# A change to a kernel

A Trainium2 kernel in raw Bass. Each change is traced through the code before it is run; then its result is given, and at the end why.

## The inputs

From the reference program:

~~~python
D_MODEL = 1024
BATCH = 1
SEQ = 1024
DEPTH = 2
GRID_W = 64
D_GROUP = 256
N_GROUPS = 4
D_MIX = N_GROUPS * D_GROUP
HEAD_DIM = 64
CONV_A_WIDTH = 31
CONV_B_WIDTH = 3
SWA_Q_HEADS = D_GROUP // HEAD_DIM
SWA_KV_HEADS = 2
SWA_WINDOW = 128
SWA_BLOCK = 128
NA_HEADS = D_GROUP // HEAD_DIM
NA_KH_MAX = 8
NA_KW = 16
ROPE_THETA = 10000.0
EPS = 1e-6
NEG_INF = -1e30
SPLIT_SIZES = (
    D_GROUP, D_GROUP, D_GROUP,
    D_GROUP, D_GROUP, D_GROUP, D_GROUP,
    SWA_Q_HEADS * HEAD_DIM, SWA_KV_HEADS * HEAD_DIM,
    SWA_KV_HEADS * HEAD_DIM, D_GROUP,
    NA_HEADS * HEAD_DIM, NA_HEADS * HEAD_DIM,
    NA_HEADS * HEAD_DIM, D_GROUP,
)
D_IN = sum(SPLIT_SIZES)
RET_HEADS = 4
RET_QK_DIM = 64
RET_V_DIM = 128
RET_CHUNK = 128
DIFF_HEADS = 4
DIFF_HEAD_DIM = 64
DIFF_V_DIM = 2 * DIFF_HEAD_DIM
Q_BLOCK = 128
FFN_HIDDEN = ((int(math.ceil(8 * D_MODEL / 3)) + 255) // 256) * 256
NORM_EPS = 1e-6
RET_Q_W = RET_HEADS * RET_QK_DIM
RET_V_W = RET_HEADS * RET_V_DIM
def setup_inputs(seed=0):
    out = dict(first_inputs(seed))
    for name, value in second_inputs(seed + 1).items():
        if name != "x":
            out[name + "_2"] = value
    return out
def setup_inputs(seed=0):
    import zlib
    import numpy as np
    out = dict(_drawn_inputs(seed))
    spreads = {}
    factors = {'conv_a_b': 2.81,
     'ln_a_b': 5.202,
     'swa_sink': 8.0,
     'na_rpb': 5.578,
     'ret_norm_2': 5.15,
     'diff_norm_2': 3.987,
     'ffn_norm_2': 2.963,
     'final_norm_2': 2.85}
    for name, (base, spread) in spreads.items():
        noise = np.random.default_rng([zlib.crc32(name.encode()), seed]).standard_normal(out[name].shape)
        drawn = base * np.exp(spread * noise) if base else spread * noise
        out[name] = __import__('jax').numpy.asarray(drawn.astype(out[name].dtype))
    for name, factor in factors.items():
        out[name] = (out[name] * factor).astype(out[name].dtype)
    return out
~~~

## The kernel

This version passes the check below. Parts that the changes do not touch are left out, as marked.

~~~python
from contextlib import ExitStack
import numpy as np
import concourse.bass as bass
from concourse import mybir
F32 = mybir.dt.float32
F32R = mybir.dt.float32r
I32 = mybir.dt.int32
ALU = mybir.AluOpType
ACT = mybir.ActivationFunctionType
P = 128
S = 1024
HALF = 512
D = 1024
KC = D // P
NB = S // P
# ... lines 16 to 18 left out
HD = 64
# ... lines 20 to 24 left out
GRID_W, KH, KW = 64, 8, 16
ROWS = S // GRID_W
ND = 2 * KH - 1
SKEW = 2 * GRID_W
BEFORE = (28, 24)
# ... lines 30 to 36 left out
C_CAW, C_CAB, C_LNG, C_LNB, C_CBW, C_SINK, C_POST = 8, 70, 72, 74, 76, 82, 86
# ... lines 38 to 47 left out
def tiles_of_round(kind, n):
    if kind == "gqa":
        return range(max(0, n - 1), min(NB, n + 2))
    if kind == "na":
        if 2 <= n <= NB - 3:
            return range(n - 2, n + 3)
        return range(0, 4) if n < 2 else range(NB - 4, NB)
    return range(0, n + 1)
def groups_of(tiles):
    tiles = list(tiles)
# ... lines 58 to 62 left out
def attention_counts(kind):
    groups = sum(4 * len(groups_of(tiles_of_round(kind, n))) for n in range(NB))
# ... lines 65 to 73 left out
def products_done(stack, i):
    first = BEFORE[stack]
# ... lines 76 to 82 left out
def heads_step(kind, n):
    return 4 * n + (9 if kind == "dif" else 7)
# ... lines 85 to 88 left out
    def __init__(self, handle, per, before=0, between=0):
        self.handle, self.per, self.before, self.between = handle, per, before, between
    def at(self, stack, l, n):
        base = self.before + (DEPTH * self.per[0] + self.between if stack else 0)
        return l * self.per[stack] + (base + n)
# ... lines 94 to 99 left out
        self.engine, self.handle, self.n = engine, handle, 0
# ... lines 101 to 114 left out
RING = ((8, 9, 10, 11, 16, 17, 18), (0, 1, 3, 5, 2, 4, 6))
W_HI = {"A22": (0, 0), "A11": (0, 1), "A12": (1, 0), "S1": (2, 0), "S3": (2, 1), "S2": (3, 0), "S4": (3, 1)}
W_LO = {"A22": (4, 0), "A11": (4, 1), "A12": (1, 1), "S1": (5, 0), "S3": (5, 1), "S2": (6, 0), "S4": (6, 1)}
G_SLOT, T_SLOT, U_SLOTS = 48, 49, (51, 52)
# ... lines 119 to 141 left out
def half_of(tile, slots, i):
    return tile[:, slots[i // 2], i % 2 * HALF:(i % 2 + 1) * HALF]
def build(nc, x_in, w_in, w_ffn, par_in, lam_in, rpb_in, c_ident, c_rope, c_gqa, c_na, c_ret, c_alibi, out):
    ctx = ExitStack()
    with ctx:
# ... lines 147 to 161 left out
        st = sb("st", [P, SLOTS, S])
        rfac = sb("rfac", [P, S])
        half = sb("half", [P, HALF])
# ... lines 165 to 182 left out
        bias_rows = nc.dram_tensor("bias_rows", (DEPTH, P, 4 * ND, GRID_W), F32, kind="Internal").ap()
# ... lines 184 to 188 left out
        esink, ssq, comb, factor = (small[:, 72 + 4 * i:76 + 4 * i] for i in range(4))
        prior = small[:, 88:96]
        token_factor = small[:, 104:112]
        ps = ctx.enter_context(nc.psum_tensor("ps", [P, 8, HALF], F32))
        sems = {}
        def signal(name, one=0, two=0, before=0, between=0):
            s = Signal(ctx.enter_context(nc.semaphore(name)), (one, two), before, between)
            sems[name] = s
            return s
# ... lines 198 to 258 left out
        ag, an, ad = (attention_counts(k) for k in ("gqa", "na", "dif"))
        both = {k: ag[k] + an[k] for k in ag}
        scored = signal("scored", both["pieces"], ad["pieces"])
        biased = signal("biased", both["pieces"], ad["pieces"])
        expd = signal("expd", both["maps"], ad["maps"])
        mixed = signal("mixed", 0, ad["units"])
        turned = signal("turned", both["groups"], ad["groups"])
        turned_out = signal("turned_out", both["groups"], ad["groups"])
        weighted = signal("weighted", both["rounds"], ad["rounds"])
        sink_ready = signal("sink_ready", ag["rounds"])
        sink_exp = signal("sink_exp", ag["rounds"])
        raw_heads = signal("raw_heads", 0, ad["rounds"])
        head_sq = signal("head_sq", 0, ad["rounds"])
# ... lines 272 to 277 stand in the diff
        r_decayed = signal("r_decayed", 0, NB)
        r_summed = signal("r_summed", 0, NB)
        r_squared = signal("r_squared", 0, NB)
        r_state = signal("r_state", 0, NB - 1)
        r_headed = signal("r_headed", 0, NB)
        r_back = signal("r_back", 0, NB)
# ... lines 284 to 303 left out
        ACC, DIAG, DIAG_LN, SQ = 22, 21, 16, (18, 19)
        ACC_X, DIAG_X, FAC_X = 11, 14, 15
        def flat(tensor, first, count):
            return tensor[:, first:first + count, :].rearrange("p a n -> p (a n)")
        def exp_buffer(kind, m):
# ... lines 309 to 311 left out
            if kind == "na":
                return space_hi[:, m % 4, :]
            return space_hi[:, m % 8, :] if m % 8 < 4 else st[:, m % 4, :]
        def exp_buffers(kind):
            return 8 if kind == "dif" else 4
        def turned_buffer(kind, g):
# ... lines 318 to 324 stand in the diff
        def head_buffer(kind, n):
            if kind == "gqa":
                return half[:, (n % 2) * 2 * P:(n % 2 + 1) * 2 * P]
            if kind == "dif":
                return rfac[:, (n % 2) * HALF:(n % 2 + 1) * HALF]
            return st[:, 10, (n % 2) * HALF:(n % 2 + 1) * HALF]
# ... lines 331 to 340 left out
        def split_index(kind, n):
            return {"gqa": 1, "na": 1 + NB + 2}[kind] + n + 1
        def rv(n, t):
            return st[:, 14 + n // 2, (n % 2) * HALF + t * P:(n % 2) * HALF + (t + 1) * P]
        def state_of(n):
            return st[:, (22, 9)[n % 2], HALF:S]
# ... lines 347 to 350 left out
        def ring(tile, p, place):
            slot, h = place
            return tile[:, RING[p % 2][slot], h * HALF:(h + 1) * HALF]
# ... lines 354 to 361 left out
        def _(sp):
            def load(pair, first):
                for j in range(2):
                    if first and j:
                        sp.wait_ge(x_in_sem[3].handle, 16)
                    if not first:
# ... lines 368 to 387 left out
            for l in range(DEPTH):
# ... lines 389 to 391 left out
                for i, c in enumerate(LAST_ORDER):
# ... lines 393 to 432 left out
        def _(pool):
            def split(stack, l, pair, free=None, heads=False):
                block0 = l * W_BLOCKS[stack] + pair * 2 + (DEPTH * W_BLOCKS[0] if stack else 0)
                for j in range(2):
                    pool.wait_ge(raw_in[j].handle, block0 * 8 + 16)
                    if free:
                        pool.wait_ge(done.handle, free[j])
                    for h in range(2):
                        if heads and j:
                            pool.wait_ge(mixed.handle, mixed.at(stack, l, LATE_SPLIT + h))
                        cols = slice(h * HALF, (h + 1) * HALF)
                        pool.tensor_tensor(w_hi[:, j, cols], w_raw[:, j, cols], ones[:, 0:1].broadcast_to([P, HALF]),
# ... lines 445 to 449 left out
            def run(stack, l, first, end, rate, skip=False, heads=False):
                if not skip:
                    split(stack, l, first, [done.at(stack, l, products_done(stack, 2 * first + j - 2)) for j in range(2)],
                          heads)
                with pool.Fori(first + 1, end) as pair:
                    at = products_done(stack, 2 * first) - 2 * first * rate
                    split(stack, l, pair, [pair * (2 * rate) + done.at(stack, l, at + (j - 2) * rate) for j in range(2)])
            def part(l, b, h, count, read=None):
                j, cols = b % 2, slice(h * HALF, (h + 1) * HALF)
# ... lines 459 to 465 left out
                pool.tensor_tensor(w_hi[:, j, cols], w_raw[:, j, cols], ones[:, 0:1].broadcast_to([P, HALF]),
# ... lines 467 to 470 left out
            def around_values(l, n, r):
# ... lines 472 to 474 left out
                pool.tensor_tensor(w_hi[:, 0, :], w_raw[:, 0, :], ones[:, 0:1].broadcast_to([P, KC * P]),
# ... lines 476 to 485 left out
            def sums(l, p):
# ... lines 487 to 499 left out
                pool.tensor_tensor(s24[:, 0:HALF], s13[:, 0:HALF], a11, ALU.add).then_inc(pair_sum.handle, 1)
                pool.wait_ge(pair_sum.handle, count(2))
                pool.tensor_tensor(s24[:, HALF:S], s24[:, 0:HALF], a12, ALU.add).then_inc(pair_sum.handle, 1)
# ... lines 503 to 529 left out
            for stack in range(2):
                first, half_end = BEFORE[stack] // 2, (BEFORE[stack] + KC) // 2
                for l in range(DEPTH):
# ... lines 533 to 538 left out
                    else:
                        run(stack, l, 0, first, 1, skip=(l == 0))
                        run(stack, l, first, half_end, 2)
# ... lines 542 to 560 left out
        def _(pe):
            def product(stack, l, n, hi, lo, chunks=KC, k0=0, before_chunk=None, between=(), after_output=False,
                        read=None, reads=(), ready=(), free=None, bank=None):
# ... lines 564 to 571 left out
                pe.wait_ge(taken.handle, taken.at(stack, l, n - 1 if free is None else free))
                i, at = 0, [(2 * b + 1) * 3 * chunks // max(1, len(between)) // 2 for b in range(len(between))]
                for k in range(chunks):
# ... lines 575 to 579 left out
                    for w, parts in ((w_hi, (hi, lo)), (w_lo, (hi,))):
                        for part in parts:
# ... lines 582 to 585 left out
                            for h in range(2):
                                last = pe.matmul(ps[:, (2 * j if bank is None else bank) + h, :], w[:, w_slot, (w_k + k) * P:(w_k + k + 1) * P],
                                                 part[:, k0 + k, h * HALF:(h + 1) * HALF],
# ... lines 589 to 598 left out
            def values(l, n, bank, ready, free, read=(), between=()):
                i, at = 0, [(2 * b + 1) * KC * NB // max(1, len(between)) // 2 for b in range(len(between))]
                for k in range(KC):
# ... lines 602 to 604 left out
                    for b in range(NB):
                        if k == 0 and b % 4 == 0:
                            free(b // 4)
# ... lines 608 to 611 left out
                        tokens = slice(b * P, (b + 1) * P)
# ... lines 613 to 632 left out
            def last_product(n, hi, lo, chunks):
# ... lines 634 to 637 left out
                for h in range(2):
                    for k in range(chunks):
                        if h and k == chunks - 2:
                            rows_of_half(0)
                        for w, part in ((w_hi, hi), (w_hi, lo), (w_lo, hi)):
                            last = pe.matmul(ps[:, 2 + h, :], w[:, w_slot, k * P:(k + 1) * P],
                                             part[:, k, h * HALF:(h + 1) * HALF],
# ... lines 645 to 647 left out
            def spread(wait, diag=DIAG, to=(5, 6), half_wait=None):
# ... lines 649 to 651 left out
                for slot in (diag, DIAG_REST[diag]):
                    for h in range(2):
                        last = pe.matmul(ps[:, to[h], :], ones_r[:, :], st_r[:, slot, h * HALF:(h + 1) * HALF],
# ... lines 655 to 664 left out
            def attention(stack, l, kind, p0, g0, r0, value, width):
                maps = 2 if kind == "dif" else 1
                units = [(n, t) for n in range(NB) for t in range(4)]
                state = {"p": 0, "g": 0, "free": None, "back": None}
                where = {}
                def scores(u, i):
                    n, t = units[u]
                    if kind == "dif":
                        for piece in pieces_of(tiles_of_round(kind, n))[i:i + 1]:
                            cols = slice(piece[0] * P, (piece[-1] + 1) * P)
                            for j in range(2):
                                p, rows = state["p"], slice(HD * j, HD * (j + 1))
                                if p == 2:
                                    pe.wait_ge(taken.handle, taken.at(stack, l, 26))
                                if p >= 4:
                                    pe.wait_ge(biased.handle, biased.at(stack, l, p0 + p - 3))
                                pe.matmul(ps[:, dif_bank(p), 0:len(piece) * P], st[rows, 4 + t, n * P:(n + 1) * P],
                                          st[rows, 18 + t, cols], start=True, stop=True).then_inc(scored.handle, 1)
                                state["p"] += 1
# ... lines 684 to 697 stand in the diff
                        for q, k in ((q_hi, k_hi), (q_lo, k_hi), (q_hi, k_lo)):
                            for j in range(2):
                                rows = slice(HD * j, HD * (j + 1))
                                last = pe.matmul(ps[:, 4 + j, 0:len(piece) * P], q[rows, c, :], k[rows, cols],
                                                 start=(q is q_hi and k is k_hi), stop=(k is k_lo))
                                if k is k_lo:
                                    last.then_inc(scored.handle, 1)
                        state["p"] += 2
                def bank_6_free():
                    if state["free"]:
                        ready, count = state["free"]
                        pe.wait_ge(ready.handle, ready.at(stack, l, count))
                def turn(u, i):
                    n, t = units[u]
                    tiles = tiles_of_round(kind, n)
                    groups = groups_of(tiles)
                    if i >= len(groups):
                        return
                    g = state["g"]
                    if i == 0:
                        if kind == "dif":
                            pe.wait_ge(mixed.handle, mixed.at(stack, l, u + 1))
                        else:
                            pe.wait_ge(expd.handle, expd.at(stack, l, (0 if kind == "gqa" else ag["maps"]) + u + 1))
                    bank_6_free()
                    e = exp_buffer(kind, maps * u)
                    for b, kt in enumerate(groups[i]):
                        c = (kt - tiles[0]) * P
                        last = pe.transpose(ps[:, 6, b * P:(b + 1) * P], e[:, c:c + P], ident)
                    last.then_inc(turned.handle, 1)
                    state["free"] = (turned_out, g0 + g + 1)
                    where.setdefault(u, []).append((g, groups[i]))
                    state["g"] += 1
                def weigh(u):
# ... lines 732 to 739 stand in the diff
                            last = pe.matmul(ps[:, 7, t * width:(t + 1) * width],
# ... lines 741 to 746 stand in the diff
                    if kind == "dif":
                        bank_6_free()
                        state["free"] = (mixed_out, r0 + n + 1)
                    else:
                        pe.wait_ge(biased.handle, biased.at(stack, l, p0 + state["p"]))
                        state["back"] = r0 + n + 1
                    for c in range(4 * width // P):
                        last = pe.transpose(ps[:, 6 if kind == "dif" else 4, c * P:(c + 1) * P],
                                            head_buffer(kind, n)[:, c * P:(c + 1) * P], ident)
                    last.then_inc(back.handle, 1)
                def step(u):
                    if 3 <= u < len(units) + 3:
                        turn(u - 3, 0)
                    if u < len(units) and kind == "dif":
                        scores(u, 0)
# ... lines 762 to 776 stand in the diff
                def evacuated(n):
                    pe.wait_ge(taken.handle, taken.at(0, l, n))
                block_of(0, before_chunk=chunk_wait(0, l, -8))
                def sums():
                    pe.wait_ge(acc_ready.handle, acc_ready.at(0, l, 0))
                    row_sums(st[:, ACC, :])
# ... lines 783 to 793 left out
                steps = attention(0, l, "gqa", 0, 0, 0,
                                  lambda t, kt: st[:, 18, kt * P + HD * (t % 2):kt * P + HD * (t % 2 + 1)], HD)
                block_of(8)
                for n in range(9, 19):
                    block_of(n, between=share("gqa", steps, n - 9))
# ... lines 799 to 801 left out
                for h in range(2):
                    for c in range(2):
                        last = pe.matmul(ps[:, 4 + h, :], ones[:, :], st[:, 12 + c, h * HALF:(h + 1) * HALF],
# ... lines 805 to 810 left out
                pe.wait_ge(mixed_out.handle, mixed_out.at(0, l, NB))
# ... lines 812 to 823 left out
                steps = attention(0, l, "na", ag["pieces"], ag["groups"], NB,
                                  lambda t, kt: st[:, 21 + kt // 4, (kt % 4) * 256 + t * HD:(kt % 4) * 256 + (t + 1) * HD],
                                  HD)
                for n in range(30, 35):
                    block_of(n, chunks=4, between=share("na", steps, n - 30))
# ... lines 829 to 832 left out
            for l in range(DEPTH):
# ... lines 834 to 839 left out
                if l == 0:
                    product(1, 0, 0, in_hi, in_lo, before_chunk=chunk_wait(1, 0, -8), between=[None, None, None, sums])
                    product(1, 0, 1, in_hi, in_lo,
                            between=[None, None, None, lambda: spread(diag_ready.mid(1), to=(4, 5))])
                    product(1, 0, 2, in_hi, in_lo,
                            between=[None, lambda: spread(diag_ready.at(1, 0, 1), DIAG_X, to=(6, 7))])
# ... lines 846 to 858 left out
                product(1, l, 12, in_hi, in_lo, ready=((0, w_part, 4), (4, w_split, 13)), free=10)
                def r_scores(n):
# ... lines 861 to 867 left out
                    for t in range(4):
                        b = HD * (t % 2)
                        last = pe.matmul(ps[:, 4 + t % 2, (t // 2) * P:(t // 2 + 1) * P], st[b:b + HD, 12 + t // 2, n * P:(n + 1) * P],
                                         st[b:b + HD, 10 + t // 2, n * P:(n + 1) * P], start=True, stop=True)
                    last.then_inc(r_scored.handle, 1)
                def r_sums(n):
# ... lines 874 to 884 left out
                    if n < NB - 1:
                        for t in range(4):
                            b = HD * (t % 2)
                            last = pe.matmul(ps[b:b + HD, 5, 256 + (t // 2) * P:256 + (t // 2 + 1) * P],
                                             st[:, 22, t * HD:(t + 1) * HD], rv(n, t), start=True, stop=True)
# ... lines 890 to 897 left out
                for n in range(NB):
                    if n >= 1:
                        product(1, l, 12 + n, in_hi, in_lo, between=[lambda: r_sums(n - 1)], free=10 if n == 1 else None,
# ... lines 901 to 911 left out
                product(1, l, 24, in_hi, in_lo, chunks=4, before_chunk=chunk_wait(1, l, 0), ready=((0, w_part, 9),), free=22, bank=2)
                product(1, l, 25, in_hi, in_lo, chunks=4, free=22, bank=0)
                pe.wait_ge(taken.handle, taken.at(1, l, 24))
                steps = attention(1, l, "dif", 0, 0, 0,
                                  lambda t, kt: st[:, 10 + kt // 2, (kt % 2) * HALF + t * P:(kt % 2) * HALF + (t + 1) * P], P)
                for n in range(26, 30):
                    first, *rest = share("dif", steps, n - 26)
                    if n > 26:
                        first()
                    product(1, l, n, in_hi, in_lo, chunks=4, between=rest if n > 26 else [first] + rest, free=25 if n == 26 else n, bank=2)
                pe.wait_ge(biased.handle, biased.at(1, l, ad["pieces"]))
                product(1, l, 30, in_hi, in_lo, chunks=4, between=share("dif", steps, 4))
# ... lines 924 to 927 left out
                def pair(p):
                    d, a = banks(p)
                    b, c = gate_banks(p)
                    to = {"P1": a, "P5": 4 if p else 7, "P6": a, "P2": b, "P7": a, "P3": c, "P4": d}
# ... lines 932 to 958 left out
                    if p == 0:
                        spread(diag_ready.at(1, l, 2), to=(4, 5), half_wait=half_diag.at(1, l, 1))
# ... lines 961 to 964 left out
                for group in FFN_GROUPS:
                    parts = (Slots(hid_hi.tile, hid_hi.slots[chunk0:]), Slots(hid_lo.tile, hid_lo.slots[chunk0:]))
                    product(1, l, n, *parts, chunks=group, before_chunk=chunk_wait(1, l, chunk0, hid_lo_ready))
# ... lines 968 to 982 left out
        def _(act):
# ... lines 984 to 988 left out
            def squares(c, scale=1.0, bank=None, turn=None):
                to = st[:, ACC, :] if c == 0 else flat(ps, bank, 2) if bank else st[:, SQ[turn % 2], :]
                act.activation(to, xt[:, c, :], ACT.Square, scale=scale).then_inc(squared.handle, 1)
# ... lines 992 to 1006 left out
            def take_factor(wait, slot=None, of=slice(5, 7)):
                act.wait_ge(spread_ready.handle, wait)
                to = rfac[:, :] if slot is None else st[:, slot, :]
                act.activation(to, ps[:, of, :], ACT.Copy).then_inc(fac_ready.handle, 1)
# ... lines 1011 to 1021 left out
            def key_hi(stack, l, kind, c):
                source, hi, _ = key_parts(kind, c)
                act.activation(hi, source, ACT.Copy).then_inc(qk_hi.handle, 1)
            def query_hi(stack, l, kind, n, p0=0):
                if n >= 2:
                    act.wait_ge(scored.handle, scored.at(stack, l, p0 + pieces_before(kind, n - 1)))
                source, hi, _ = query_parts(kind, n)
                act.activation(hi, source, ACT.Copy).then_inc(qk_hi.handle, 1)
            def attention(stack, l, kind, p0, g0, r0):
                maps = 2 if kind == "dif" else 1
                units = [(n, t) for n in range(NB) for t in range(4)]
                state = {"g": 0, "p": 0}
                def exps(u, between=None):
                    n, t = units[u]
                    tiles = tiles_of_round(kind, n)
                    if maps == 2 or t % 2 == 0:
                        state["p"] += 2 * len(pieces_of(tiles))
                    for j in range(maps):
# ... lines 1040 to 1043 left out
                        act.wait_ge(biased.handle, biased.at(stack, l, p0 + state["p"] - (1 - lane)))
# ... lines 1045 to 1051 left out
                def groups(u, i):
                    n, t = units[u]
                    for group in groups_of(tiles_of_round(kind, n))[i:i + 1]:
                        g = state["g"]
                        act.wait_ge(turned.handle, turned.at(stack, l, g0 + g + 1))
                        w = len(group) * P
                        act.activation(turned_buffer(kind, g)[:, 0:w], ps[:, 6, 0:w], ACT.Copy
                                       ).then_inc(turned_out.handle, 1)
                        state["g"] += 1
                def head_squares(n):
                    act.wait_ge(weighted.handle, weighted.at(stack, l, r0 + n + 1))
                    if n >= 2:
                        act.wait_ge(headed.handle, headed.at(stack, l, r0 + n - 1))
                    raw = raw_buffer(n)
                    act.activation(raw, ps[:, 7, :], ACT.Copy).then_inc(raw_heads.handle, 1)
                    act.wait_ge(raw_heads.handle, raw_heads.at(stack, l, n + 1))
# ... lines 1068 to 1071 left out
                def step(u):
                    if 3 <= u < len(units) + 3:
                        groups(u - 3, 0)
                    for n in range(NB):
                        if kind == "dif" and u == heads_step(kind, n) + 2:
                            act.wait_ge(back.handle, back.at(stack, l, n + 1))
                            act.activation(st[:, 4:8, n * P:(n + 1) * P], ps[:, 6, :].rearrange("p (c q) -> p c q", c=4),
                                           ACT.Identity, scale=cur[:, C_DN:C_DN + 1]).then_inc(mixed_out.handle, 1)
# ... lines 1080 to 1109 left out
            act.dma_start(st[:, 6, 0:DEPTH * 4 * HD], lam_in).then_inc(lam_sem.handle, 16)
            for l in range(DEPTH):
# ... lines 1112 to 1115 left out
                for i, slot in enumerate((19, 20, 17)):
                    act.wait_ge(taken.handle, taken.at(0, l, i + 1))
                    for a in range(4):
                        to = 32 * (a ^ 1)
                        act.dma_start(st[to:to + 32, i, :], st[32 * a:32 * a + 32, slot, :]).then_inc(swapped[i].handle, 16)
# ... lines 1121 to 1136 left out
                steps = attention(0, l, "gqa", 0, 0, 0)
# ... lines 1138 to 1145 left out
                act.wait_ge(scored.handle, scored.at(0, l, ag["pieces"]))
# ... lines 1147 to 1149 left out
                rows = bias_rows[l]
                for to, of in ((rows[0:64], raw), (rows[64:128, 1:4 * ND], raw[:, 0:4 * ND - 1]),
                               (rows[64:128, 0:1], raw[:, 0:1])):
                    act.dma_start(to, of[:, :, 0:GRID_W]).then_inc(rows_in.handle, 16)
# ... lines 1154 to 1184 left out
                act.wait_ge(mixed_out.handle, mixed_out.at(0, l, 2 * NB))
# ... lines 1186 to 1188 left out
            for l in range(DEPTH):
# ... lines 1190 to 1214 left out
                act.wait_ge(mixed_out.handle, mixed_out.at(1, l, NB))
# ... lines 1216 to 1235 left out
                def pair_rounded(p, i):
# ... lines 1237 to 1254 left out
                    to = sl_r[:, RING[p % 2][slot], 0:S if i < 3 else HALF]
                    act.activation(to, source, ACT.Copy).then_inc(pair_hi.handle, 1)
                def carry(p, i):
# ... lines 1258 to 1268 left out
                    to, of = ((ps[:, b, :], a), (half[:, :], 4 if p else 7), (ps[:, c, :], a), (ps[:, d, :], a))[i]
                    act.activation(to, ps[:, of, :], ACT.Copy).then_inc(carried.handle, 1)
# ... lines 1271 to 1354 left out
        def _(dve):
# ... lines 1356 to 1362 left out
            def evacuate_values(l, n, bank, slot, q):
                dve.wait_ge(done.handle, done.at(1, l, n + 2))
                for h in range(2):
                    to = st[:, slot + 2 * h:slot + 2 * h + 2, :].rearrange("p a (b x) -> p (a b) x", b=2)
# ... lines 1367 to 1415 left out
            def rsqrt(x, y, t, steps=(0, 1, 2, 3)):
                if 0 in steps:
                    link(dve.tensor_scalar(t.bitcast(I32), x.bitcast(I32), 1, None, ALU.logical_shift_right))
                    link(dve.tensor_scalar(y.bitcast(I32), t.bitcast(I32), -1.0, float(0x5F3759DF), ALU.mult, ALU.add))
                for _ in range(len(steps) - (0 in steps)):
# ... lines 1421 to 1423 left out
            def row_root(wait, count, after=None, bank=4, turn=None):
# ... lines 1425 to 1434 left out
                for _ in range(3):
# ... lines 1436 to 1444 left out
            def diagonals(diag, bank, first=0):
                rounded, work = ps[:, bank, 8:16], ps[:, bank, 16:24]
                for slot, part, b in ((diag, rounded, first), (DIAG_REST[diag], work, 0)):
                    last = dve.tensor_tensor(st_r[:, slot, b * P:NB * P].rearrange("p (b c) -> p b c", b=NB - b),
                                             ident.unsqueeze(1).broadcast_to([P, NB - b, P]),
                                             part[:, b:NB].unsqueeze(2).broadcast_to([P, NB - b, P]), ALU.mult)
# ... lines 1451 to 1462 left out
            def attention(stack, l, kind, p0, g0, r0, bias, finish):
                maps = 2 if kind == "dif" else 1
                m0 = ag["maps"] if kind == "na" else 0
                width = P if kind == "dif" else HD
                units = [(n, t) for n in range(NB) for t in range(4)]
                state = {"p": 0}
                def scores(u, i):
                    n, t = units[u]
                    tiles = tiles_of_round(kind, n)
                    for piece in pieces_of(tiles)[i:i + 1]:
                        for j in range(2):
                            m = 2 * u + j if kind == "dif" else u + j
                            i = 2 * t + j if kind == "dif" else t + j
                            first = cur[:, C_SINK + i:C_SINK + i + 1] if kind == "gqa" else 3.0e38
                            dve.wait_ge(scored.handle, scored.at(stack, l, p0 + state["p"] + 1))
                            if piece[0] > tiles[0]:
                                first = negm[:, n % 2, i:i + 1]
                                dve.wait_ge(biased.handle, biased.at(stack, l, p0 + state["p"] + 1 - 2))
                            elif m >= exp_buffers(kind):
                                turned_units = (m - exp_buffers(kind)) // maps + 1
                                gi = sum(len(groups_of(tiles_of_round(kind, units[v][0]))) for v in range(turned_units))
                                dve.wait_ge(turned.handle, turned.at(stack, l, g0 + gi))
                            dve.sem_inc(dve_step)
                            a, w = (piece[0] - tiles[0]) * P, len(piece) * P
                            dve.tensor_tensor_reduce(exp_buffer(kind, m)[:, a:a + w], ps[:, dif_bank(state["p"]) if kind == "dif" else 4 + j, 0:w],
                                                     bias(n, t if kind == "dif" else t + j)[:, a:a + w], -SCALE, first,
                                                     ALU.add, ALU.min, negm[:, n % 2, i:i + 1]).then_inc(biased.handle, 1)
                            state["p"] += 1
                def sink(n):
                    dve.wait_ge(biased.handle, biased.at(stack, l, p0 + state["p"]))
                    dve.tensor_tensor(comb, negm[:, n % 2, 0:4], cur[:, C_SINK:C_SINK + 4], ALU.subtract
                                      ).then_inc(sink_ready.handle, 1)
                def mix(u):
                    n, t = units[u]
# ... lines 1497 to 1510 left out
                def heads(n):
                    if kind == "dif":
                        rsqrt(stat[:, 0:4], root[:, 0:4], tmp[:, 0:4], (3,))
                        link(dve.tensor_tensor(factor, root[:, 0:4],
                                               rinv[:, n % 2, :].rearrange("p (a b) -> p a b", b=2)[:, :, 0], ALU.mult))
                    else:
                        dve.wait_ge(expd.handle, expd.at(stack, l, m0 + 4 * n + 4))
                        total = lsum[:, n % 2, 0:4]
                        if kind == "gqa":
# ... lines 1520 to 1533 stand in the diff
                    if u < len(units) and kind == "dif":
                        scores(u, 0)
# ... lines 1536 to 1542 stand in the diff
                        scores(u - u % 2, u % 2)
                    if kind == "dif" and u % 4 == 1 and u >= 9:
                        rsqrt(stat[:, 0:4], root[:, 0:4], tmp[:, 0:4], (2,))
                    if u < len(units) and kind == "dif":
                        scores(u, 1)
                    if kind != "dif" and u % 4 == 2 and 2 <= u // 4 + 1 < NB:
                        query_lo(stack, l, kind, u // 4 + 1)
                    for n in range(NB):
                        if kind == "dif" and u == heads_step(kind, n) - 1:
                            head_root(n)
                        if kind != "na" and u == heads_step(kind, n):
                            heads(n)
                    if kind == "gqa" and u % 4 == 3 and u < len(units):
# ... lines 1556 to 1572 left out
            def lambdas():
                dve.wait_ge(lam_sem.handle, 16)
                dve.wait_ge(mask_in.handle, 16)
                lam = st[:, 6, 0:DEPTH * 4 * HD].rearrange("p (l v d) -> p l v d", l=DEPTH, v=4)
                for l in range(DEPTH):
                    for i in range(2):
                        k = 2 * l + i
                        link(dve.tensor_tensor_reduce(st[:, 7, k * HD:(k + 1) * HD], lam[:, l, 2 * i, :], lam[:, l, 2 * i + 1, :],
# ... lines 1581 to 1592 left out
            for l in range(DEPTH):
# ... lines 1594 to 1611 left out
                def tap(acc, source, weight, d, first):
                    a, b = max(0, -d), S - max(0, d)
                    if first:
# ... lines 1615 to 1620 left out
                def conv_taps(count):
                    for _ in range(min(count, len(taps))):
                        k, c = taps.pop(0)
                        w = cur[:, C_CAW + TAPS_A * c + k:C_CAW + TAPS_A * c + k + 1]
                        link(tap(st[:, 12 + c, :], st[:, 14 + c, :], w, k - mid, k == mid))
                def gate(k):
                    dve.wait_ge(tanh_ready.handle, tanh_ready.at(0, l, 2 + k + 1))
# ... lines 1628 to 1639 stand in the diff
                    if stage == 0:
                        dve.wait_ge(taken.handle, taken.at(0, l, 18 + 3 * i))
                        link(dve.tensor_tensor(cx, st[:, 8, :], st[:, 9, :], ALU.mult))
                        link(tap(y, cx, w(1), 0, True))
                        link(tap(y, cx, w(0), -1, False))
                        link(tap(y, cx, w(2), 1, False))
# ... lines 1646 to 1663 left out
                dve.wait_ge(vt_ready.handle, vt_ready.at(0, l, 2))
                evacuate(0, l, 7, st[:, 8, :])
                gate_input(1)
                key_lo(0, l, "gqa", 0, 1)
                query_lo(0, l, "gqa", 0)
                query_lo(0, l, "gqa", 1)
# ... lines 1670 to 1676 stand in the diff
                    for i, work in enumerate(share("gqa", steps, n - 9)):
                        work()
                        conv_taps(2 if i == 2 else 1)
                        if i == 1 and n <= 16:
                            gate(n - 9)
# ... lines 1682 to 1719 left out
                for c in range(2):
                    key_lo(0, l, "na", c, 1 + NB + c + 1)
# ... lines 1722 to 1724 left out
                query_lo(0, l, "na", 0)
                query_lo(0, l, "na", 1)
# ... lines 1727 to 1731 left out
                def bias_of_heads(first):
                    rows = by_row[:, first * ND:(first + 2) * ND]
                    link(dve.scalar_tensor_tensor(rows, rows, 1.0 / SCALE,
                                                  mask[:, 0:GRID_W].unsqueeze(1).broadcast_to([P, 2 * ND, GRID_W]),
# ... lines 1736 to 1741 left out
                def na_bias(n, t):
                    if 2 <= n <= NB - 3:
                        return inner_h[:, t, :]
                    r = 2 * tiles_of_round("na", n)[0] - 2 * n + KH - 1
                    return table_h[:, t, r * GRID_W:(r + 8) * GRID_W]
                dve.tensor_tensor(inner_h, table_h[:, :, 3 * GRID_W:13 * GRID_W],
                                  mask[:, GRID_W:11 * GRID_W].unsqueeze(1).broadcast_to([P, 4, 10 * GRID_W]),
# ... lines 1749 to 1755 stand in the diff
                    if c == KC - KEPT:
                        dve.wait_ge(x_back.handle, x_back.at(0, l, 16))
                    add_to_x(0, l, 28 + c, c)
                dve.wait_ge(mixed_out.handle, mixed_out.at(0, l, 2 * NB))
                split_lo(0, l, 0, lambda c: st[:, c, :], chunks=range(4, 8))
# ... lines 1761 to 1763 left out
            for l in range(DEPTH):
# ... lines 1765 to 1809 left out
                def r_next(n):
                    dve.wait_ge(r_summed.handle, r_summed.at(1, l, n + 1))
                    if n < NB - 1:
                        for t in range(4):
                            b = HD * (t % 2)
                            a = slice(t * P, (t + 1) * P)
                            i = dve.scalar_tensor_tensor(state_of(n + 1)[b:b + HD, a], state_of(n)[b:b + HD, a],
                                                         chunk_decay(t), ps[b:b + HD, 5, 256 + (t // 2) * P:256 + (t // 2 + 1) * P],
# ... lines 1818 to 1825 left out
                    dve.tensor_tensor(half[:, :].rearrange("p (t e) -> p t e", t=4),
                                      ps[:, 6, :].rearrange("p (t e) -> p t e", t=4),
                                      root[:, 0:4].unsqueeze(2).broadcast_to([P, 4, P]), ALU.mult
# ... lines 1829 to 1853 left out
                steps = attention(1, l, "dif", 0, 0, 0, lambda n, t: space_lo[:, t, S - (n + 1) * P:S], None)
                for c in range(2, KC - 1):
                    for work in share("dif", steps, c - 2):
                        work()
                    add_to_x(1, l, 24 + c, c, bank=2 if c < 6 else None)
                dve.wait_ge(mixed_out.handle, mixed_out.at(1, l, NB))
# ... lines 1860 to 1864 left out
                def halves(c):
                    return xt[:, c, 0:HALF], xt[:, c, HALF:S]
                def op_sums(i):
                    t4 = half_of(sl, X_LO["T4"], i)
                    (x0, _), (y0, y1), g = halves(i), halves(4 + i), 4 + i
# ... lines 1870 to 1889 left out
                def pair_rest(p):
# ... lines 1891 to 1893 left out
                    for i, (hi, lo, source) in enumerate((
                            (sl_r[:, RING[p % 2][0], :], sl_r[:, RING[p % 2][4], :], raw[:, HALF:3 * HALF]),
                            (ring(sl_r, p, (1, 0)), ring(sl_r, p, (1, 1)), raw[:, 3 * HALF:4 * HALF]))):
# ... lines 1897 to 1909 left out
                def hidden(p):
                    d, a = banks(p)
                    g, t, to = sl[:, G_SLOT, :], sl[:, T_SLOT, :], sl[:, U_SLOTS[p % 2], :]
# ... lines 1913 to 2011 left out
def constants():
# ... lines 2013 to 2025 left out
    na = np.concatenate([col, np.repeat(row, GRID_W, axis=1)], axis=1)
# ... lines 2027 to 2051 left out
def weight_stream(i):
# ... lines 2053 to 2057 left out
    for l in range(DEPTH):
# ... lines 2059 to 2061 left out
        rows = np.concatenate([np.arange(512)] + head_columns(512) + [np.arange(768, 1024)])
        blocks += half_blocks(i["w_out"][l], (rows[:512], rows[512:]))
    for l in range(DEPTH):
# ... lines 2065 to 2068 left out
        for group in FFN_GROUPS:
            rows = np.arange(P * chunk, P * (chunk + group))
# ... lines 2071 to 2075 left out
    return np.stack([np.concatenate([weight_block(i[name][l], every, c) for name in ("w_up_2", "w_gate_2")], axis=1)
                     for l in range(DEPTH) for c in columns(0, HC)])
# ... lines 2078 to 2117 left out
~~~

## The check

Each version is built for the chip and then run in the instruction-level simulator with its race detector on. The run must end, and the outputs must be finite and agree with the reference within bounds. A version can fail by a data race, a semaphore race, a deadlock, NaN or inf, wrong values, a read of memory that it has not written, or a refusal by the build. The simulator fills memory that was never written with NaN and refuses most reads of bytes that still belong to an earlier tile.

## Change 1, to the kernel above

~~~diff
--- before.py
+++ after.py
@@ -272,6 +272,7 @@
         headed = signal("headed", both["rounds"], ad["rounds"])
         back = signal("back", both["rounds"], ad["rounds"])
         mixed_out = signal("mixed_out", both["rounds"], ad["rounds"])
+        taken_out = signal("taken_out", both["rounds"])
         alibi_in = signal("alibi_in", 0, 16)
         retc_in = signal("retc_in", 0, 16)
         r_scored = signal("r_scored", 0, NB)
@@ -318,7 +319,11 @@
             if kind == "gqa":
                 g %= 3
                 return flat(st, 21, 2)[:, 3 * P * (g + 2):3 * P * (g + 3)]
+            if kind == "na":
+                return st[:, (8, 9, 1, 2)[g % 8 // 2], (g % 2) * HALF:(g % 2 + 1) * HALF]
             return st[:, 8 + (g % 4) // 2, (g % 2) * HALF:(g % 2 + 1) * HALF]
+        def weighted_chunks():
+            return ps[:, 7, 0:2 * P].rearrange("p (c q) -> p c q", c=2)
         def raw_buffer(n):
             return st[:, 15, (n % 2) * HALF:(n % 2 + 1) * HALF]
         unread = mask_gqa[:, :].bitcast(mybir.dt.bfloat16)
@@ -684,14 +689,14 @@
                         return
                     if t == 0 and i == 0:
                         pe.wait_ge(qk_lo.handle, qk_lo.at(stack, l, split_index(kind, n)))
-                    if state["back"]:
-                        pe.wait_ge(mixed_out.handle, mixed_out.at(stack, l, state["back"]))
-                        state["back"] = None
                     _, q_hi, q_lo = query_parts(kind, n)
                     c = t // 2
                     _, k_hi, k_lo = key_parts(kind, c)
                     for piece in pieces_of(tiles_of_round(kind, n))[i:i + 1]:
                         p = state["p"]
+                        if state["back"]:
+                            pe.wait_ge(mixed_out.handle, mixed_out.at(stack, l, state["back"]))
+                            state["back"] = None
                         if p >= 2:
                             pe.wait_ge(biased.handle, biased.at(stack, l, p0 + p))
                         cols = slice(piece[0] * P, (piece[-1] + 1) * P)
@@ -732,8 +737,7 @@
                     n, t = units[u]
                     tiles = tiles_of_round(kind, n)
                     if t == 0 and n >= 1:
-                        free = raw_heads if kind == "dif" else headed
-                        pe.wait_ge(free.handle, free.at(stack, l, r0 + n))
+                        pe.wait_ge(raw_heads.handle, raw_heads.at(stack, l, n))
                     for g, group in where[u]:
                         pe.wait_ge(turned_out.handle, turned_out.at(stack, l, g0 + g + 1))
                         for b, kt in enumerate(group):
@@ -741,6 +745,26 @@
                                              turned_buffer(kind, g)[:, b * P:(b + 1) * P],
                                              value(t, kt), start=(kt == tiles[0]), stop=(kt == tiles[-1]))
                     if t == 3:
+                        last.then_inc(weighted.handle, 1)
+                def weigh_pair(u):
+                    n, t = units[u]
+                    tiles = tiles_of_round(kind, n)
+                    if t == 0 and n >= 1:
+                        pe.wait_ge(taken_out.handle, taken_out.at(stack, l, r0 + n))
+                    place = {}
+                    for v in (u, u + 1):
+                        for g, group in where[v]:
+                            place.update({(v, kt): (g, b) for b, kt in enumerate(group)})
+                    g, _ = where[u + 1][-1]
+                    pe.wait_ge(turned_out.handle, turned_out.at(stack, l, g0 + g + 1))
+                    for kt in tiles:
+                        for v in (u, u + 1):
+                            g, b = place[v, kt]
+                            rows = slice(HD * (v - u), HD * (v - u + 1))
+                            last = pe.matmul(weighted_chunks()[rows, t // 2, :], value(t + v - u, kt),
+                                             turned_buffer(kind, g)[:, b * P:(b + 1) * P],
+                                             start=(kt == tiles[0]), stop=(kt == tiles[-1]))
+                    if t == 2:
                         last.then_inc(weighted.handle, 1)
                 def turn_back(n):
                     pe.wait_ge(headed.handle, headed.at(stack, l, r0 + n + 1))
@@ -762,15 +786,17 @@
                     for n in range(NB):
                         if u == heads_step(kind, n) + 2:
                             turn_back(n)
-                    if 4 <= u < len(units) + 4:
+                    if kind != "dif":
+                        if u % 2 and 5 <= u < len(units) + 5:
+                            weigh_pair(u - 5)
+                        if u < len(units):
+                            scores(u - u % 2, u % 2)
+                    elif 4 <= u < len(units) + 4:
                         weigh(u - 4)
                     if 3 <= u < len(units) + 3:
                         turn(u - 3, 1)
-                    if u < len(units):
-                        if kind == "dif":
-                            scores(u, 1)
-                        else:
-                            scores(u - u % 2, u % 2)
+                    if u < len(units) and kind == "dif":
+                        scores(u, 1)
                 return [lambda u=u: step(u) for u in range(STEPS)]
             for l in range(DEPTH):
                 block_of = lambda n, **k: product(0, l, n, in_hi, in_lo, **k)
@@ -1520,14 +1546,15 @@
                             dve.wait_ge(sink_exp.handle, sink_exp.at(stack, l, n + 1))
                             link(dve.tensor_tensor(total, total, esink, ALU.add))
                         link(dve.reciprocal(factor, total))
-                        dve.wait_ge(weighted.handle, weighted.at(stack, l, r0 + n + 1))
-                    outputs = raw_buffer(n) if kind == "dif" else ps[:, 7, 0:4 * width]
                     if n >= 2:
                         dve.wait_ge(back.handle, back.at(stack, l, r0 + n - 1))
-                    dve.tensor_tensor(head_buffer(kind, n)[:, 0:4 * width].rearrange("p (t e) -> p t e", t=4),
-                                      outputs.rearrange("p (t e) -> p t e", t=4),
-                                      factor.unsqueeze(2).broadcast_to([P, 4, width]), ALU.mult
-                                      ).then_inc(headed.handle, 1)
+                    to = head_buffer(kind, n)[:, 0:4 * width].rearrange("p (t e) -> p t e", t=4)
+                    factors = factor.unsqueeze(2).broadcast_to([P, 4, width])
+                    if kind == "dif":
+                        dve.tensor_tensor(to, raw_buffer(n).rearrange("p (t e) -> p t e", t=4), factors, ALU.mult
+                                          ).then_inc(headed.handle, 1)
+                    else:
+                        dve.tensor_copy(to, factors).then_inc(headed.handle, 1)
                 def step(u):
                     if kind == "dif" and 2 <= u < len(units) + 2:
                         mix(u - 2)
@@ -1536,7 +1563,15 @@
                     for n in range(NB):
                         if finish and u == heads_step(kind, n) + 2:
                             dve.wait_ge(back.handle, back.at(stack, l, r0 + n + 1))
-                            finish(n).then_inc(mixed_out.handle, 1)
+                            dve.wait_ge(taken_out.handle, taken_out.at(stack, l, r0 + n + 1))
+                            y = st[:, finish:finish + 2, n * P:(n + 1) * P]
+                            dve.tensor_tensor(y, ps[:, 4, 0:2 * P].rearrange("p (c q) -> p c q", c=2), y, ALU.mult
+                                              ).then_inc(mixed_out.handle, 1)
+                        if finish and u == heads_step(kind, n) + 1:
+                            dve.wait_ge(weighted.handle, weighted.at(stack, l, r0 + n + 1))
+                            y = st[:, finish:finish + 2, n * P:(n + 1) * P]
+                            dve.scalar_tensor_tensor(y, weighted_chunks(), 0.5, y, ALU.mult, ALU.mult
+                                                     ).then_inc(taken_out.handle, 1)
                     if kind == "na" and heads_step(kind, 0) <= u <= heads_step(kind, NB - 1) and u % 4 == 3:
                         heads(u // 4 - 1)
                     if u < len(units) and kind != "dif":
@@ -1628,12 +1663,6 @@
                     link(dve.scalar_tensor_tensor(st[:, (4, 5, 0, 1, 2, 3, 6, 7)[k], :], st[:, 10 + k % 2, :], 1.0,
                                                   st[:, 8 + k % 2, :],
                                                   ALU.add, ALU.mult))
-                def back_to_chunks(first):
-                    def finish(n):
-                        y = st[:, first:first + 2, n * P:(n + 1) * P]
-                        return dve.scalar_tensor_tensor(y, ps[:, 4, 0:2 * P].rearrange("p (c q) -> p c q", c=2), 0.5, y,
-                                                        ALU.mult, ALU.mult)
-                    return finish
                 def gated_conv(i, stage):
                     cx, y = st[:, 10, :], st[:, 11, :]
                     w = lambda k: cur[:, C_CBW + TAPS_B * i + k:C_CBW + TAPS_B * i + k + 1]
@@ -1670,7 +1699,7 @@
                 steps = attention(0, l, "gqa", 0, 0, 0,
                                   lambda n, t: mask_gqa[:, (tiles_of_round("gqa", n)[0] - n + 1) * P:
                                                         (tiles_of_round("gqa", n)[-1] - n + 2) * P],
-                                  back_to_chunks(4))
+                                  4)
                 conv_taps(4)
                 evacuate(0, l, 8, st[:, 8, :])
                 for n in range(9, 19):
@@ -1749,7 +1778,7 @@
                                   ALU.add).then_inc(bias_ready.handle, 1)
                 add_to_x(0, l, 29, 1)
                 dve.wait_ge(bias_ready.handle, bias_ready.at(0, l, 1))
-                steps = attention(0, l, "na", ag["pieces"], ag["groups"], NB, na_bias, back_to_chunks(6))
+                steps = attention(0, l, "na", ag["pieces"], ag["groups"], NB, na_bias, 6)
                 for c in range(2, KC - 1):
                     for work in share("na", steps, c - 2):
                         work()
~~~

### Trace

1. Hunks in order.
- New signal `taken_out`, `both["rounds"]` per layer in stack 0.
- `turned_buffer` for "na" becomes 8 halves in `st` slots 8, 9, 1, 2. `weighted_chunks()` is `ps[:, 7, 0:256]` as [P, 2, 128].
- PE `scores`: the `mixed_out` wait moves inside the piece loop.
- PE `weigh`: waits on `raw_heads`, no longer on `headed`.
- PE `weigh_pair`: new, writes bank 7 transposed, waits on `taken_out` and `turned_out`, increments `weighted` at t == 2.
- PE `step`: for gqa and na, `weigh_pair(u - 5)` on odd u, and `scores` now precedes `turn(u - 3, 1)`.
- DVE `heads`: drops the `weighted` wait and copies broadcast factors into `head_buffer`.
- DVE `step`: at `heads_step + 1` multiplies y by bank 7; at `heads_step + 2` multiplies y by bank 4.
- `back_to_chunks` removed; `finish` becomes slot 4 (gqa) or 6 (na).

2. Shapes and flags of `weigh_pair`. Stationary `value(t + v - u, kt)` is [128, 64], moving is [128, 128], the output is 64 partitions by 128 columns starting at partition 0 or 64. The kernel uses the same form at `ps[b:b + HD, 5, ...]`. Two groups are open in bank 7 at once, on partitions 0-63 and 64-127. The Trainium skill, "PSUM — Partial Sum Buffer", states that groups in different quadrants of one bank are independent. The pair t = 2 clears bits after the pair t = 0 has finished accumulating, and data stays. Layout: head t + j sits in chunk t // 2, rows 64j, which is what the transpose of `head_buffer` columns c·128 to (c+1)·128 gives. y·0.5·weighted·factor is the former product.

3. Counts. `weighted` gets one increment per round: odd u gives units 0, 2, 4, ..., 30, and t == 2 occurs at u = 4n + 7. The last is u = 35 < 37. `taken_out` gets one per round at u = 4n + 8, last at 36; STEPS reaches at least 37 since `turn_back(7)` is at 28 + 7 + 2. Total per layer 16 = `both["rounds"]`.

4. Can bank 7 deadlock or collide? PE step 4n + 5 waits for `taken_out` r0 + n, which DVE gives at step 4(n-1) + 8 = 4n + 4, after `weighted` r0 + n from PE step 4n + 3. For n = 1: PE 7, DVE 8, PE 9. For n = 7: PE 31, DVE 32, PE 33. The chain runs forward, and DVE's read of bank 7 completes before PE's next write. At na n = 0 there is no wait, but line 811 `pe.wait_ge(mixed_out..., NB)` follows all gqa reads through `taken_out`.

5. Bank 4. `turn_back(n)` at PE step 4n + 9 sets `state["back"]`, then `scores(4n + 8, 1)` in the same step. If the round has a second piece, PE waits for `mixed_out` n + 1, given at DVE step 4n + 9 before its own `scores`, needing only `back` and `taken_out`. Without a second piece the wait is deferred to the next step, still ahead of the next write to bank 4. The two in-place DVE updates of y are separated by `dve.wait_ge(taken_out..., r0 + n + 1)`, which closes that read-after-write.

6. `head_buffer` and `factor`. The copy keeps `back` r0 + n - 1 against the earlier transposes. `factor` is written through `link`. Its next rewrite at DVE step 4n + 11 follows the `back` wait at 4n + 9, which follows `headed`. A broadcast SBUF source to an SBUF destination is a legal DVE copy.

7. gqa ring, `g %= 3`. The cutting in `groups_of` is left out; a gqa buffer is 3·128 wide and rounds hold at most 3 tiles, so one group per unit, g = unit. ACT writes buffer g % 3 in `groups` after only `act.wait_ge(turned..., g0 + g + 1)`. The protection of a buffer is therefore PE order: `turn(v)` increments `turned` after earlier matmuls. The Trainium skill, "TensorE: Matmul & The Clock Gate", states that matmuls complete in program order. So the reader of unit v - 3 has to be issued before `turn(v, 0)`.

8. Before the change: `weigh(v)` at step v + 4, `turn(v + 3, 0)` at step v + 6, ordered. After the change, by hand:
- step 3: turn unit 0, buffer 0.
- step 4: turn unit 1, buffer 1.
- step 5: turn unit 2, buffer 2; then `weigh_pair(0)` reads buffers 0, 1.
- step 6: turn unit 3, buffer 0; its reader was at step 5, ordered.
- step 7: turn unit 4, buffer 1 (reader at step 5); `weigh_pair(2)` reads buffers 2, 0.
- step 8: turn unit 5, buffer 2; reader at step 7.
- step 9: turn unit 6, buffer 0 (unit 3, read at step 7); `weigh_pair(4)` reads buffers 1, 2.
- step 34: turn unit 31, buffer 1 (unit 28, read at step 33); step 35 reads units 30, 31.
At an odd step three units are live, u - 5, u - 4, u - 3, in three buffers. The ring suffices.

9. na ring of 8. Rounds 2 to 5 have 5 tiles, and a half holds 4, so two groups per unit. At an odd step the pair holds 4 groups and `turn(u - 3, 0)` one more, 5 live, which is why 4 no longer suffices; with 8, group g + 8 is turned at least four units later, step v + 7 against a read at v + 5 at the latest. `where[u + 1][-1]` exists: unit v + 1 is turned at step v + 4 with both i. `turned_out` counts in order on ACT, so the single wait covers all four groups.

10. Are slots 1 and 2 free during na? `gate(k)` writes slots (4, 5, 0, 1, 2, 3, 6, 7), so slots 0-3 hold mixed chunks for the output product. Those are consumed in split form: after na `split_lo(..., chunks=range(4, 8))` reads only chunks 4 to 7 of `st`, while blocks 28 to 34 run with `chunks=4` from `in_hi`, `in_lo`. The split of chunks 0-3 is thus done before block 28, whose matmuls precede the na turns on PE. ACT first writes slot 1 at g = 4, after `turned`, behind block 28. Whether lines 1722-1752 place `by_row`, `table_h`, `inner_h` or the na query parts in slots 1 or 2 is left out. The printed uses are slot 10 (heads), 21-22 (values), 6-7 (y), `space_hi` (exps).

11. Removed waits. The old `weigh` wait on `headed` guarded bank 7 and is replaced by `taken_out`. The `weighted` wait moved from `heads` to the new reader. Does the earlier `heads` disturb bank 4? `turn_back` still waits for `biased` at `state["p"]`, and `mixed_out` of round n - 1 precedes it through a later `scores` wait; at the tail, n = 7 waits on `headed` 8 from DVE step 35, after the bank 4 read issued at step 33. Completion of that read is signalled by `mixed_out`: `state["back"]` from step 33 is unconsumed as `scores` stops at u = 31. Correction is needed here: before the change, `state["back"]` from step 33 was unconsumed too, with `heads(7)` at step 35 behind `link`ed DVE instructions, and these links remain (`link(dve.reciprocal(...))`). The sequence of instructions between the read and `heads(7)` is unchanged but for the `weighted` wait dropped from `heads`.

12. dif. r0 = 0, so `raw_heads.at(stack, l, n)` equals the former value, and step order is the same.

13. Weighing. No printed line gives a fault. The riskiest new accesses are ACT's writes to slots 1 and 2, ordered behind PE's `turned` and the earlier split of chunks 0-3, and the reuse of bank 7, closed by `pe.wait_ge(taken_out.handle, taken_out.at(stack, l, r0 + n))`. The gqa ring of 3 holds exactly. The forecast is a pass, with a race on slots 1-2 as the residual risk.

Verdict before the run: it passes the check (chance of passing: 70 in 100).

### Result

The version passed the check. It also gave the right result on a Trainium2 chip.

## Why change 1 passed

A near version failed with a data race:

~~~text
PsumBankConflict: PSUM bank conflict (core 0): DVE READ(ps) and the earlier PE WRITE(ps) both use PSUM bank 7, partitions 0-31, and nothing orders them: the earlier instruction is PE instruction #628 and engine DVE is only synchronized with PE instructions through #623.
Prior Instruction I-2931 :  PE Matmult out=[dt.float32@ps_set+3840:[[4096, 64], [1, 128]]] in=[dt.float32@st_55_set+22912:[[23552, 128], [1, 128]], dt.float32@st_55_set+18688:[[23552, 128], [1, 64]]] start_tensor_calc=False stop_tensor_calc=True tile_size=(128, 64) tile_position=(0, 0) 
[cut]
~~~

From that version to this one (the hunks that bear on the fault; one other is left out):

~~~diff
--- before.py
+++ after.py
@@ -273,5 +273,5 @@
         back = signal("back", both["rounds"], ad["rounds"])
         mixed_out = signal("mixed_out", both["rounds"], ad["rounds"])
-        rated = signal("rated", both["rounds"])
+        taken_out = signal("taken_out", both["rounds"])
         alibi_in = signal("alibi_in", 0, 16)
         retc_in = signal("retc_in", 0, 16)
@@ -323,6 +323,6 @@
                 return st[:, (8, 9, 1, 2)[g % 8 // 2], (g % 2) * HALF:(g % 2 + 1) * HALF]
             return st[:, 8 + (g % 4) // 2, (g % 2) * HALF:(g % 2 + 1) * HALF]
-        def weighted_pair(n):
-            return ps[:, 7, (n % 2) * 2 * P:(n % 2 + 1) * 2 * P]
+        def weighted_chunks():
+            return ps[:, 7, 0:2 * P].rearrange("p (c q) -> p c q", c=2)
         def raw_buffer(n):
             return st[:, 15, (n % 2) * HALF:(n % 2 + 1) * HALF]
@@ -750,6 +750,6 @@
                     n, t = units[u]
                     tiles = tiles_of_round(kind, n)
-                    if t == 0 and n >= 2:
-                        pe.wait_ge(mixed_out.handle, mixed_out.at(stack, l, r0 + n - 1))
+                    if t == 0 and n >= 1:
+                        pe.wait_ge(taken_out.handle, taken_out.at(stack, l, r0 + n))
                     place = {}
                     for v in (u, u + 1):
@@ -762,5 +762,5 @@
                             g, b = place[v, kt]
                             rows = slice(HD * (v - u), HD * (v - u + 1))
-                            last = pe.matmul(weighted_pair(n)[rows, t // 2 * P:(t // 2 + 1) * P], value(t + v - u, kt),
+                            last = pe.matmul(weighted_chunks()[rows, t // 2, :], value(t + v - u, kt),
                                              turned_buffer(kind, g)[:, b * P:(b + 1) * P],
                                              start=(kt == tiles[0]), stop=(kt == tiles[-1]))
@@ -1564,11 +1564,13 @@
                         if finish and u == heads_step(kind, n) + 2:
                             dve.wait_ge(back.handle, back.at(stack, l, r0 + n + 1))
+                            dve.wait_ge(taken_out.handle, taken_out.at(stack, l, r0 + n + 1))
                             y = st[:, finish:finish + 2, n * P:(n + 1) * P]
-                            dve.scalar_tensor_tensor(y, ps[:, 4, 0:2 * P].rearrange("p (c q) -> p c q", c=2), 0.5, y,
-                                                     ALU.mult, ALU.mult).then_inc(rated.handle, 1)
-                            dve.wait_ge(rated.handle, rated.at(stack, l, r0 + n + 1))
+                            dve.tensor_tensor(y, ps[:, 4, 0:2 * P].rearrange("p (c q) -> p c q", c=2), y, ALU.mult
+                                              ).then_inc(mixed_out.handle, 1)
+                        if finish and u == heads_step(kind, n) + 1:
                             dve.wait_ge(weighted.handle, weighted.at(stack, l, r0 + n + 1))
-                            dve.tensor_tensor(y, weighted_pair(n).rearrange("p (c q) -> p c q", c=2), y, ALU.mult
-                                              ).then_inc(mixed_out.handle, 1)
+                            y = st[:, finish:finish + 2, n * P:(n + 1) * P]
+                            dve.scalar_tensor_tensor(y, weighted_chunks(), 0.5, y, ALU.mult, ALU.mult
+                                                     ).then_inc(taken_out.handle, 1)
                     if kind == "na" and heads_step(kind, 0) <= u <= heads_step(kind, NB - 1) and u % 4 == 3:
                         heads(u // 4 - 1)
~~~

The riskiest place is PSUM bank 7, which `weigh_pair` writes on PE and DVE reads each round. The deciding rule comes from the Trainium skill, "PSUM — Partial Sum Buffer": two engines on one bank and quadrant at once collide even on disjoint columns. The message applies the same rule.

The near version alternated halves of bank 7 through `weighted_pair(n)` and made round n wait only for `mixed_out.at(stack, l, r0 + n - 1)`, so PE ran a round ahead of DVE. The message's offset 3840 is 7·512 + 256, the half of an odd round, on 64 partitions from partition 0. The value operand at 18688 = 18·1024 + 2·128 is tile `kt` = 2, and the operand at 22912 is block 2 of gqa buffer 1, so it is a matmul of `weigh_pair(4)`, round 1 at step 9, which had no wait under `n >= 2`. The DVE read is likely the other half, round 0 at step 9, ordered against PE only by its waits on `back` and `weighted`, neither of which covers `weigh_pair(4)`. By the skill page such an overlap raises a hardware error on trn2 (not run there).

This version reads bank 7 at `heads_step + 1` and increments `taken_out` on that read. PE's first write of the next round stands behind `pe.wait_ge(taken_out.handle, taken_out.at(stack, l, r0 + n))` for `n >= 1`. For round 0 the cycle is PE step 7, DVE step 8, PE step 9. The DVE wait on `taken_out` orders the two in-place updates of `y`.

The trace in hindsight. The forecast was right. Step 4 decided it: the chain `weighted`, `taken_out`, `weigh_pair` closes the bank 7 conflict that the near version hit.

Step 11 is right that `state["back"]` "from step 33 is unconsumed". The value set by `turn_back(5)` at step 29 is consumed by step 30 at the latest, which orders `turn_back(6)` at step 33; only `turn_back(7)` at step 37 has no `mixed_out` wait for the round before it.

Steps 7, 9, 10 and 11 rested on left-out lines (`groups_of`, the slots of the na tables, `link`). The run settles for the checker that slots 1 and 2 are free during na and that the last use of bank 4 is ordered.

To carry over. When a change makes PE write a PSUM bank that DVE reads each round, check that PE's next write to that bank and quadrant waits for the completion of the latest read, first round included. Alternating column halves of one bank gives no separation.
